# Second feed-forward block of the first column group: half or whole width for the last down projection, with the matching running counts of Pool's residual adds

A Trainium2 kernel in raw Bass, reviewed for correctness before it was run.

## The reference

~~~python
import jax, jax.numpy as jnp
from jax import lax
import numpy as np
D_MODEL = 1024
BATCH = 1
SEQ = 1024
DEPTH = 1
DEC_BATCH = 1
DEC_SEQ = 32
PAST_LEN = 512
CHUNK = 64
D_MIX = D_MODEL
D_CONV = D_MIX // 2
CONV_W = 3
N_HEADS = 8
HEAD_DIM = (D_MIX - D_CONV) // N_HEADS
N_KV_HEADS = 2
GROUP = N_HEADS // N_KV_HEADS
IDX_HEADS = 8
IDX_DIM = 64
TOPK_MAX = 256
Q_BLOCK = 128
N_MEM = 256
MEM_HEADS = 4
MEM_HEAD_DIM = D_MODEL // MEM_HEADS
D_FF = 2816
ALPHA = (2.0 * DEPTH) ** 0.25
BETA = (8.0 * DEPTH) ** -0.25
LN_EPS = 1e-5
MIX_SPLITS = (D_CONV, D_CONV, D_CONV, N_HEADS * HEAD_DIM, N_KV_HEADS * HEAD_DIM,
              N_KV_HEADS * HEAD_DIM, IDX_HEADS * IDX_DIM, IDX_DIM, IDX_HEADS)
D_MIX_IN = sum(MIX_SPLITS)
kernel_name = "hybrid_conv_dsa_streaming_step"
def _layer_norm(x, g, b):
    xf = x.astype(jnp.float32)
    mu = xf.mean(-1, keepdims=True)
    var = jnp.square(xf - mu).mean(-1, keepdims=True)
    y = (xf - mu) * lax.rsqrt(var + LN_EPS) * g.astype(jnp.float32) + b.astype(jnp.float32)
    return y.astype(x.dtype)
def _swiglu(x, w_gate, w_up, w_down):
    return (jax.nn.silu(x @ w_gate) * (x @ w_up)) @ w_down
def _dsa_attention(q, k, v, qi, ki, wi, q_pos, k_pos, top_k):
    b, t = q.shape[:2]
    qb = min(Q_BLOCK, t)
    nb = t // qb
    k_chunk = k_pos // CHUNK
    gather = jax.vmap(lambda rows, ids: rows[ids])
    def blocks(a):
        return a.reshape((b, nb, qb) + a.shape[2:]).swapaxes(0, 1)
    def one_block(args):
        q_b, qi_b, wi_b, qpos_b = args
        q_chunk = qpos_b // CHUNK
        logits = jnp.einsum('bqhd,bsd->bqsh', qi_b, ki)
        score = jnp.einsum('bqsh,bqh->bqs', jax.nn.relu(logits), wi_b).astype(jnp.float32)
        admissible = k_chunk[None, :] <= q_chunk[:, None]
        score = jnp.where(admissible[None], score, -jnp.inf)
        _, idx = lax.top_k(score, top_k)
        k_sel = gather(k, idx)
        v_sel = gather(v, idx)
        valid = k_chunk[idx] <= q_chunk[None, :, None]
        s = jnp.einsum('bqhgd,bqkhd->bqhgk', q_b, k_sel).astype(jnp.float32) * (HEAD_DIM ** -0.5)
        s = jnp.where(valid[:, :, None, None, :], s, -jnp.inf)
        p = jax.nn.softmax(s, axis=-1).astype(v.dtype)
        return jnp.einsum('bqhgk,bqkhd->bqhgd', p, v_sel)
    out = lax.map(one_block, (blocks(q), blocks(qi), blocks(wi), q_pos.reshape(nb, qb)))
    return out.swapaxes(0, 1).reshape(q.shape)
def _mem_attention(x, mem_k, mem_v, w_q, w_o):
    b, t, _ = x.shape
    q = (x @ w_q).reshape(b, t, MEM_HEADS, MEM_HEAD_DIM)
    s = jnp.einsum('bthd,bmhd->bhtm', q, mem_k).astype(jnp.float32) * (MEM_HEAD_DIM ** -0.5)
    p = jax.nn.softmax(s, axis=-1).astype(mem_v.dtype)
    o = jnp.einsum('bhtm,bmhd->bthd', p, mem_v).reshape(b, t, MEM_HEADS * MEM_HEAD_DIM)
    return o @ w_o
def _layer(x, conv_prev, k_past, v_past, ik_past, mem_k, mem_v, pos0, top_k, p):
    b, t, _ = x.shape
    x = _layer_norm(ALPHA * x + 0.5 * _swiglu(x, p['ffn1_gate'], p['ffn1_up'], p['ffn1_down']),
                    p['ln1_g'], p['ln1_b'])
    proj = x @ p['w_mix_in']
    h, gate_b, gate_c, q, k, v, qi, ki, wi = jnp.split(
        proj, np.cumsum(MIX_SPLITS)[:-1].tolist(), axis=-1)
    u = gate_c * h
    u_pad = jnp.concatenate([conv_prev, u], axis=1)
    w = p['conv_w']
    conv = sum(w[j] * u_pad[:, j:j + t] for j in range(CONV_W))
    y_conv = gate_b * conv
    new_conv = u_pad[:, -(CONV_W - 1):]
    q = q.reshape(b, t, N_KV_HEADS, GROUP, HEAD_DIM)
    k = k.reshape(b, t, N_KV_HEADS, HEAD_DIM)
    v = v.reshape(b, t, N_KV_HEADS, HEAD_DIM)
    qi = qi.reshape(b, t, IDX_HEADS, IDX_DIM)
    wi = wi * ((IDX_HEADS * IDX_DIM) ** -0.5)
    k_all = jnp.concatenate([k_past, k], axis=1)
    v_all = jnp.concatenate([v_past, v], axis=1)
    ki_all = jnp.concatenate([ik_past, ki], axis=1)
    q_pos = pos0 + jnp.arange(t)
    k_pos = jnp.arange(k_all.shape[1])
    y_attn = _dsa_attention(q, k_all, v_all, qi, ki_all, wi, q_pos, k_pos, top_k)
    y_attn = y_attn.reshape(b, t, N_HEADS * HEAD_DIM)
    mix = jnp.concatenate([y_conv, y_attn], axis=-1) @ p['w_mix_out']
    x = _layer_norm(ALPHA * x + mix, p['ln2_g'], p['ln2_b'])
    x = _layer_norm(ALPHA * x + _mem_attention(x, mem_k, mem_v, p['w_mem_q'], p['w_mem_o']),
                    p['ln3_g'], p['ln3_b'])
    x = _layer_norm(ALPHA * x + 0.5 * _swiglu(x, p['ffn2_gate'], p['ffn2_up'], p['ffn2_down']),
                    p['ln4_g'], p['ln4_b'])
    return x, new_conv, k, v, ki
def setup_inputs(seed: int = 0) -> dict:
    key = jax.random.key(seed)
    ks = iter(jax.random.split(key, 40))
    f32 = jnp.float32
    def nrm(shape, scale=1.0):
        return jax.random.normal(next(ks), shape, f32) * scale
    def gain():
        return 1.0 + nrm((DEPTH, D_MODEL), 0.05)
    def bias():
        return nrm((DEPTH, D_MODEL), 0.02)
    return {
        "x_prompt": nrm((BATCH, SEQ, D_MODEL)),
        "x_sample": nrm((DEC_BATCH, DEC_SEQ, D_MODEL)),
        "cache_conv": nrm((DEPTH, DEC_BATCH, CONV_W - 1, D_CONV)),
        "cache_k": nrm((DEPTH, DEC_BATCH, PAST_LEN, N_KV_HEADS, HEAD_DIM)),
        "cache_v": nrm((DEPTH, DEC_BATCH, PAST_LEN, N_KV_HEADS, HEAD_DIM)),
        "cache_idx_k": nrm((DEPTH, DEC_BATCH, PAST_LEN, IDX_DIM)),
        "cache_mem_k": nrm((DEPTH, DEC_BATCH, N_MEM, MEM_HEADS, MEM_HEAD_DIM)),
        "cache_mem_v": nrm((DEPTH, DEC_BATCH, N_MEM, MEM_HEADS, MEM_HEAD_DIM)),
        "mem_prompt": nrm((BATCH, N_MEM, D_MODEL)),
        "ffn1_gate": nrm((DEPTH, D_MODEL, D_FF), D_MODEL ** -0.5),
        "ffn1_up": nrm((DEPTH, D_MODEL, D_FF), D_MODEL ** -0.5),
        "ffn1_down": nrm((DEPTH, D_FF, D_MODEL), BETA * D_FF ** -0.5),
        "ln1_g": gain(), "ln1_b": bias(),
        "w_mix_in": nrm((DEPTH, D_MODEL, D_MIX_IN), D_MODEL ** -0.5),
        "conv_w": nrm((DEPTH, CONV_W, D_CONV), CONV_W ** -0.5),
        "w_mix_out": nrm((DEPTH, D_MIX, D_MODEL), BETA * D_MIX ** -0.5),
        "ln2_g": gain(), "ln2_b": bias(),
        "w_mem_q": nrm((DEPTH, D_MODEL, MEM_HEADS * MEM_HEAD_DIM), D_MODEL ** -0.5),
        "w_mem_k": nrm((DEPTH, D_MODEL, MEM_HEADS * MEM_HEAD_DIM), D_MODEL ** -0.5),
        "w_mem_v": nrm((DEPTH, D_MODEL, MEM_HEADS * MEM_HEAD_DIM), D_MODEL ** -0.5),
        "w_mem_o": nrm((DEPTH, MEM_HEADS * MEM_HEAD_DIM, D_MODEL), BETA * D_MODEL ** -0.5),
        "ln3_g": gain(), "ln3_b": bias(),
        "ffn2_gate": nrm((DEPTH, D_MODEL, D_FF), D_MODEL ** -0.5),
        "ffn2_up": nrm((DEPTH, D_MODEL, D_FF), D_MODEL ** -0.5),
        "ffn2_down": nrm((DEPTH, D_FF, D_MODEL), BETA * D_FF ** -0.5),
        "ln4_g": gain(), "ln4_b": bias(),
    }
def reference(x_prompt, x_sample, cache_conv, cache_k, cache_v, cache_idx_k, cache_mem_k, cache_mem_v,
              mem_prompt, ffn1_gate, ffn1_up, ffn1_down, ln1_g, ln1_b, w_mix_in, conv_w, w_mix_out,
              ln2_g, ln2_b, w_mem_q, w_mem_k, w_mem_v, w_mem_o, ln3_g, ln3_b,
              ffn2_gate, ffn2_up, ffn2_down, ln4_g, ln4_b):
    b_p, t_p, _ = x_prompt.shape
    top_k_prompt = min(TOPK_MAX, t_p // 4)
    top_k_sample = min(TOPK_MAX, (cache_k.shape[2] + x_sample.shape[1]) // 4)
    past = cache_k.shape[2]
    y_p, y_s = x_prompt, x_sample
    conv_p, k_p, v_p, ik_p, mk_p, mv_p = [], [], [], [], [], []
    conv_s, k_s, v_s, ik_s = [], [], [], []
    for l in range(DEPTH):
        p = dict(ffn1_gate=ffn1_gate[l], ffn1_up=ffn1_up[l], ffn1_down=ffn1_down[l],
                 ln1_g=ln1_g[l], ln1_b=ln1_b[l], w_mix_in=w_mix_in[l], conv_w=conv_w[l],
                 w_mix_out=w_mix_out[l], ln2_g=ln2_g[l], ln2_b=ln2_b[l],
                 w_mem_q=w_mem_q[l], w_mem_o=w_mem_o[l], ln3_g=ln3_g[l], ln3_b=ln3_b[l],
                 ffn2_gate=ffn2_gate[l], ffn2_up=ffn2_up[l], ffn2_down=ffn2_down[l],
                 ln4_g=ln4_g[l], ln4_b=ln4_b[l])
        mem_k = (mem_prompt @ w_mem_k[l]).reshape(b_p, N_MEM, MEM_HEADS, MEM_HEAD_DIM)
        mem_v = (mem_prompt @ w_mem_v[l]).reshape(b_p, N_MEM, MEM_HEADS, MEM_HEAD_DIM)
        dt = x_prompt.dtype
        y_p, c_new, k_new, v_new, ik_new = _layer(
            y_p, jnp.zeros((b_p, CONV_W - 1, D_CONV), dt),
            jnp.zeros((b_p, 0, N_KV_HEADS, HEAD_DIM), dt), jnp.zeros((b_p, 0, N_KV_HEADS, HEAD_DIM), dt),
            jnp.zeros((b_p, 0, IDX_DIM), dt), mem_k, mem_v, 0, top_k_prompt, p)
        conv_p.append(c_new); k_p.append(k_new); v_p.append(v_new); ik_p.append(ik_new)
        mk_p.append(mem_k); mv_p.append(mem_v)
        y_s, c_new, k_new, v_new, ik_new = _layer(
            y_s, cache_conv[l], cache_k[l], cache_v[l], cache_idx_k[l],
            cache_mem_k[l], cache_mem_v[l], past, top_k_sample, p)
        conv_s.append(c_new); k_s.append(k_new); v_s.append(v_new); ik_s.append(ik_new)
    return (y_p, y_s,
            jnp.stack(conv_p), jnp.stack(k_p), jnp.stack(v_p), jnp.stack(ik_p),
            jnp.stack(mk_p), jnp.stack(mv_p),
            jnp.stack(conv_s), jnp.stack(k_s), jnp.stack(v_s), jnp.stack(ik_s))
_drawn_inputs = setup_inputs
def setup_inputs(seed=0):
    import zlib
    import numpy as np
    out = dict(_drawn_inputs(seed))
    spreads = {}
    factors = {'ln2_b': 2.865, 'ln3_b': 2.827, 'ln4_b': 2.93}
    for name, (base, spread) in spreads.items():
        noise = np.random.default_rng([zlib.crc32(name.encode()), seed]).standard_normal(out[name].shape)
        drawn = base * np.exp(spread * noise) if base else spread * noise
        out[name] = __import__('jax').numpy.asarray(drawn.astype(out[name].dtype))
    for name, factor in factors.items():
        out[name] = (out[name] * factor).astype(out[name].dtype)
    return out
~~~

## The kernel before

This version passed the check below.

Parts that the change does not touch are left out, as marked.

~~~python
from contextlib import ExitStack
import concourse.bass as bass
from concourse import mybir
F32 = mybir.dt.float32
F32R = mybir.dt.float32r
ALU = mybir.AluOpType
ACT = mybir.ActivationFunctionType
AX_X = mybir.AxisListType.X
P = 128
D = 1024
KD = D // P
F = 2816
SEQ = 1024
DEC = 32
PAST = 512
HALF = SEQ // 2
SKEYS = PAST + DEC
CHUNK = 64
DH = 64
HEADS = 8
N_MEM = 256
DCONV = 512
KC = DCONV // P
GC = HALF + DEC
EPS = 1e-5
ALPHA = 2.0 ** 0.25
ATT_SCALE = DH ** -0.5
MEM_SCALE = 256.0 ** -0.5
WI_SCALE = (8 * 64) ** -0.5
TAKEN = -3.0e38
CLOSED = -2.0e38
CUT = -2.5e38
FAR = -1.0e30
DVE_LOW = [0, 7]
POOL_LOW = [1, 2, 3, 4, 5, 6]
MEAN_AT, POWER_AT = 288, 296
FFN_PARTS = [(0, 6), (6, 8), (14, 8)]
RING = 4
class Group:
    def __init__(self, index):
        self.index = index
        self.sample = index == 1
        self.cols = HALF + (DEC if self.sample else 0)
        self.tiles = [(128 * t, 128) for t in range(4)] + ([(HALF, DEC)] if self.sample else [])
        self.halves = [(0, 256), (256, self.cols - 256)]
        self.half_tiles = [[0, 1], [2, 3] + ([4] if self.sample else [])]
    def stat_cols(self, h):
        return [min(self.tiles[t][0], self.cols - P) for t in self.half_tiles[h]]
GROUPS = [Group(0), Group(1)]
def score_tiles(g):
    if not g.sample:
        return [(2, 128, 384, 32), (3, 128, 512, 32)]
    return [(t, 128, 128 * (5 + t), 32) for t in range(4)] + [(4, DEC, SKEYS, (SKEYS // 4) // 8)]
# ... lines 54 to 65 left out
SCORE_AT = {}
# ... lines 67 to 71 left out
SCORE_COLS = _at
OFF_H, OFF_B, OFF_C = 0, DCONV, 2 * DCONV
OFF_Q = 3 * DCONV
OFF_K = OFF_Q + 512
OFF_V = OFF_K + 128
OFF_QI = OFF_V + 128
OFF_KI = OFF_QI + 512
KIW = 72
MIX_TILES = [("kiw", 0, OFF_KI, KIW), ("k", 0, OFF_K, 128), ("v", 0, OFF_V, 128)]
# ... lines 81 to 89 left out
class Product:
    def __init__(self, p, tile, name, j, g, half, nk, rows):
# ... lines 92 to 94 left out
        self.turn = p // 2
        self.col, self.w = (0, g.cols if g else N_MEM) if half is None else g.halves[half]
        if half is None and self.w > 512:
            self.parts = [(256, 0, 256), (512, 256, self.w - 256)]
        else:
# ... lines 100 to 104 left out
        self.tell()
    def tell(self, which=0, after_norm=None, norm=None, kind="", f=0, part=0):
        self.which, self.after_norm, self.norm = which, after_norm, norm
        self.kind, self.f, self.part = kind, f, part
class Plan:
# ... lines 110 to 115 left out
    def add(self, tile, name, j, g, half, nk, rows=P):
        pr = Product(len(self.products), tile, name, j, g, half, nk, rows)
        self.products.append(pr)
        return pr
    def stage(self, name, g, tiles, nk, blocks, **facts):
        made, k = [], 0
        base = len(self.weights)
        self.weights += [(*src, nk) for src, _, _ in tiles]
        while k < len(tiles):
            halves = blocks(k)
            size = min(RING, len(tiles) - k) if halves else 1
            for half in (0, 1) if halves else (None,):
                for i in range(size):
                    src, j, more = tiles[k + i]
                    pr = self.add(base + k + i, name, j, g, half, nk, src[2])
                    pr.tell(**facts, **more)
                    made.append(pr)
            k += size
        return made
    def ffn(self, which, g, after_norm, norm):
        made = []
        for part, (f0, nf) in enumerate(FFN_PARTS):
            tiles = [((f"ffn{which}_{kind}", P * f, P, 0), f, dict(kind=kind, f=f - f0, part=part))
                     for f in range(f0, f0 + nf) for kind in ("gate", "up")]
            split = part == 0 and after_norm is not None
            ups = self.stage("ffn", g, tiles, KD, lambda k: split and k < RING, which=which,
                             after_norm=after_norm if split else None)
            for pr in ups:
                if pr.kind == "up":
                    self.events += 1
                    pr.event = self.events
                    self.hidden_done[which, g.index, part, pr.f, pr.half] = self.events
                    for half in (0, 1) if pr.half is None else ():
                        self.hidden_done[which, g.index, part, pr.f, half] = self.events
                    if pr.half is not None:
                        self.hidden_done[which, g.index, part, pr.f, None] = self.events
            final = part == len(FFN_PARTS) - 1
            tiles = [((f"ffn{which}_down", P * d, P, f0), d, dict(kind="down", part=part)) for d in range(KD)]
            downs = self.stage("ffn", g, tiles, nf, lambda k: final, which=which,
                               norm=norm if final else None)
            made += ups + downs
        return made
    def square(self, name, weight, g, **facts):
        tiles = [((weight, P * j, P, 0), j, {}) for j in range(KD)]
        return self.stage(name, g, tiles, KD, lambda k: True, **facts)
def norm_strands(made, following, norm, alpha):
    last = [pr for pr in made if pr.half == 1][-4:]
    for h, four in ((0, last), (1, [pr for pr in following if pr.half == 0][:4])):
        def at(i, where, *steps):
            (four[i].mid if where == "mid" else four[i].end).extend([("norm", norm, h, s) for s in steps])
        at(0, "mid", 0)
        if four[0].pair:
            at(1, "mid", 1)
        else:
            at(0, "end", 1)
        at(1, "end", 2, 3)
        at(2, "mid", 4, 5)
        at(2, "end", 6)
        at(3, "mid", 7, 8)
        at(3, "end", 9, 10)
        if alpha:
            at(3, "end", 11)
def memory_strands(memq, memo):
    where = [(p, w) for p in memq[5:] + memo[:4] for w in ("mid", "end")][1:]
    starts = {(0, 0): 0, (1, 0): 6, (0, 1): 13, (1, 1): 21}
    for (h, q), at in starts.items():
# ... lines 182 to 189 left out
def make_plan():
# ... lines 191 to 194 left out
    tiles = [((f"w_mem_{'kv'[j // KD]}", P * (j % KD), P, 0), j, {}) for j in range(2 * KD)]
    segments.append(("memkv", None, plan.stage("memkv", None, tiles, KD, lambda k: False)))
    def front(g, norm):
        ffn = plan.ffn(1, g, None, norm)
        tiles = [(("w_mix_in", c0, m, 0), j, dict(kind=kind, f=i)) for j, (kind, i, c0, m) in enumerate(MIX_TILES)]
        mix = plan.stage("mix", g, tiles, KD, lambda k: k < RING, after_norm=norm)
        pair_up(mix)
        norm_strands(ffn, mix, norm, False)
        if g.index == 1:
            ffn[0].mid.append(("select", 0))
        mix[14].end.append(("tokens",))
        return ffn + mix
    def back(g, norm):
        mixout = plan.square("mixout", "w_mix_out", g, norm=norm)
# ... lines 209 to 212 left out
        memory_strands(memq, memo)
        ffn = plan.ffn(2, g, norm + 1, None)
        pair_up([pr for pr in ffn[:2 * RING]])
        norm_strands(memo, ffn, norm + 1, True)
        if g.index == 0:
            ffn[2 * RING].mid.append(("select", 1))
        else:
            ffn[2 * RING].mid.append(("gains",))
            for t in range(4):
                ffn[12 + 12 * t].end.append(("early", t))
            last = [pr for pr in ffn if pr.half == 1][-4:]
            last[0].end.append(("final", 0))
            last[1].end.append(("final", 1))
            last[3].end.extend([("final", t) for t in (2, 3, 4)])
        return mixout + memq + memo + ffn
    segments.append(("chain", g0, front(g0, 0)))
    segments.append(("idx", g0, []))
    segments.append(("load", g1, []))
    segments.append(("chain", g1, front(g1, 1)))
    segments.append(("idx", g1, []))
    segments.append(("att", g0, []))
    segments.append(("chain", g0, back(g0, 2)))
    segments.append(("att", g1, []))
    segments.append(("chain", g1, back(g1, 4)))
    seen = set()
    for pr in plan.products:
        pr.first = pr.tile not in seen
        seen.add(pr.tile)
    for pr in reversed(plan.products):
        pr.last = pr.tile in seen
        seen.discard(pr.tile)
    return plan
PLAN = make_plan()
NT = len(PLAN.weights)
MEMORY_UNITS = [(0, 0), (1, 0), (0, 1), (1, 1)]
MS_AT, MO_AT = {}, {}
_s = _o = 0
for _g in GROUPS:
    for _h, _q in MEMORY_UNITS:
        MS_AT[_g.index, _h, _q], MO_AT[_g.index, _h, _q] = _s, _o
        _s += len(_g.half_tiles[_h])
        _o += 4 + (len(_g.half_tiles[_h]) == 3)
LOAD_AT = {0: 0, 1: len(load_tiles(GROUPS[0]))}
ATT_AT = {0: 0, 1: len(att_jobs(GROUPS[0]))}
IDX_AT = {0: 0, 1: len(idx_jobs(GROUPS[0]))}
TOK_AT = {0: 0, 1: len(GROUPS[0].tiles)}
FFN_AT = {(1, 0): 0, (1, 1): 1, (2, 0): 2, (2, 1): 3}
EARLY = len(GROUPS[0].tiles)
def half_norm(g, h):
    return g.halves[h]
def encoder_step(nc, ins, outs):
    ctx = ExitStack()
    with ctx:
        at = [(nc.sbuf_base + 31) // 32 * 32]
        def region(size):
            start = at[0]
            at[0] += (size + 31) // 32 * 32
            return start
        def place(name, shape, dtype, offset):
            return nc.alloc_sbuf_tensor_at(name, shape, dtype, offset=offset)
        r_xh = region(KD * GC * 4)
        r_xl = region(KD * GC * 4)
        r_hh = region(KD * GC * 4)
        r_hl = region(KD * GC * 4)
        r_y = region(KD * GC * 4)
        XH = place("XH", [P, KD, GC], F32R, r_xh)
        XL = place("XL", [P, KD, GC], F32R, r_xl)
        HH = place("HH", [P, KD, GC], F32R, r_hh)
        HL = place("HL", [P, KD, GC], F32R, r_hl)
        Y = place("Y", [P, KD, GC], F32, r_y)
        QX = place("QX", [P, KD, GC], F32, r_hh)
        YCH = place("YCH", [P, KC, GC], F32R, r_hl)
        YCL = place("YCL", [P, KC, GC], F32R, r_hl + KC * GC * 4)
        QIS = place("QIS", [P, HEADS, GC], F32R, r_xl)
        QA0 = place("QA0", [P, KC, GC], F32, r_xh)
        KIC = place("KIC", [P, 2, SEQ], F32R, r_xh + KC * GC * 4)
        PT = place("PT", [P, 8, 4, P], F32, r_xl)
        QM = place("QM", [P, KD, GC], F32, r_hh)
        WRAW = place("WRAW", [P, 2, KD, P], F32, region(2 * D * 4))
        WH = place("WH", [P, RING, KD, P], F32R, region(RING * D * 4))
        WL = place("WL", [P, RING, KD, P], F32R, region(RING * D * 4))
        KPA = place("KPA", [P, SEQ], F32, region(SEQ * 4))
        KPB = place("KPB", [P, SEQ], F32, region(SEQ * 4))
        KSA = place("KSA", [P, SKEYS], F32, region(SKEYS * 4))
        KSB = place("KSB", [P, SKEYS], F32, region(SKEYS * 4))
        VP = place("VP", [P, 8, P], F32, region(SEQ * 4))
        VS = place("VS", [P, 5, P], F32, region(5 * P * 4))
        MKT = place("MKT", [P, KD, N_MEM], F32, region(KD * N_MEM * 4))
        MV = place("MV", [P, 2, D], F32, region(2 * D * 4))
        r_kip = region(SEQ * 4)
        KIP = place("KIP", [P, SEQ], F32, r_kip)
        CK = place("CK", [P, 4, 192], F32, r_kip)
        KIS = place("KIS", [P, SKEYS], F32, region(SKEYS * 4))
        r_sc = region(SCORE_COLS * 4)
        SC = place("SC", [P, SCORE_COLS], F32, r_sc)
        QA1 = place("QA1", [P, KC, GC], F32, r_kip)
        assert r_kip + KC * GC * 4 <= r_sc + 4 * SCORE_AT[1, 0]
        MVT = place("MVT", [P, KD, N_MEM], F32, r_sc)
        CMKT = place("CMKT", [P, KD, N_MEM], F32, r_sc + 8192)
        MKTS = place("MKTS", [P, KD, N_MEM], F32, r_sc)
        MVS = place("MVS", [P, 2, D], F32, r_sc + 8192)
        YT = place("YT", [P, 2, KD, P], F32, r_sc)
        YOUT = place("YOUT", [P, 2, D], F32, r_sc + 8192)
        r_a = region(8704)
        r_b = region(10240)
        FG = place("FG", [P, 2, GC], F32, r_a)
        FP_ = place("FP", [P, GC], F32, r_a + 2 * GC * 4)
        KVT = place("KVT", [P, 3, GC], F32, r_a)
        PTM = place("PTM", [P, 2, 2, 288], F32, r_a)
        PM = place("PM", [P, 2, 2, N_MEM], F32, r_a + 4608)
        KISC = place("KISC", [P, 2, SKEYS], F32R, r_a)
        XOUT = place("XOUT", [P, 2, D], F32, r_a)
        CSUM = place("CSUM", [P, GC], F32, r_b)
        QSUM = place("QSUM", [P, GC], F32, r_b + GC * 4)
        SQ = place("SQ", [P, 2, GC], F32, r_b + 2 * GC * 4)
        DIAG = place("DIAG", [P, 3, P], F32, r_b + 4 * GC * 4)
        TOK = place("TOK", [P, 2, 328], F32, r_b)
        HB = place("HB", [P, GC], F32, r_b + 2624)
        UB = place("UB", [P, 548], F32, r_b + 2624 + 2176)
        CB = place("CB", [P, 548], F32, r_b + 2624 + 2176 + 2208)
        RB = place("RB", [P, 4, 512], F32, r_b)
        GB = place("GB", [P, 2, D], F32, r_b)
        XT = place("XT", [P, 4, D], F32, r_a)
        PR = place("PR", [P, 4, 1024], F32, r_a)
        MKTOK = place("MKTOK", [P, 2, D], F32, r_a)
        CMK = place("CMK", [P, 2, D], F32, r_a + 8192)
# ... lines 339 to 343 left out
        MSQ = place("MSQ", [P, 3], F32, region(32))
        VAR = place("VAR", [P, 3], F32, region(32))
        INV = place("INV", [P, 3], F32, region(32))
        GCOL = place("GCOL", [P, 3, KD], F32, region(96))
        BCOL = place("BCOL", [P, 3, KD], F32, region(96))
        DM = place("DM", [P, 256], F32, region(1024))
        WI = place("WI", [P, 5, 8], F32, region(160))
        CW = place("CW", [P, 3, KC], F32, region(64))
        CPREV = place("CPREV", [P, KC, 2], F32, region(32))
        TAILP = place("TAILP", [P, KC, 2], F32, region(32))
        TAILS = place("TAILS", [P, KC, 2], F32, region(32))
        ST = place("ST", [P, 2, 12], F32, region(96))
        MVAR = place("MVAR", [P, 2, 2], F32, region(32))
        VE = place("VE", [P, 2], F32, region(32))
        RSTD = place("RSTD", [P, 2], F32, region(32))
        MHALF = place("MHALF", [P, 1], F32, region(32))
        M8 = place("M8", [P, 8], F32, region(32))
        MX = place("MX", [P, 2, 2], F32, region(32))
        NM = place("NM", [P, 2, 2], F32, region(32))
        RS = place("RS", [P, 2, 2], F32, region(32))
        RR = place("RR", [P, 2, 2], F32, region(32))
        assert at[0] <= nc.sbuf_usable_end, (at[0], nc.sbuf_usable_end)
        LIN = ctx.enter_context(nc.psum_tensor("LIN", [P, 2, 1024], F32))
        TR = ctx.enter_context(nc.psum_tensor("TR", [P, 2, 1024], F32))
        spill_q = [nc.dram_tensor(f"spill_q{i}", [P, KC, GC], F32, kind="Internal").ap() for i in range(2)]
        mem_keys = nc.dram_tensor("mem_keys", [P, KD, N_MEM], F32, kind="Internal").ap()
        spill_y = [nc.dram_tensor(f"spill_y{i}", [P, KD, GC], F32, kind="Internal").ap() for i in range(2)]
        spill_ch = [nc.dram_tensor(f"spill_ch{i}", [P, KC, GC], F32, kind="Internal").ap() for i in range(2)]
        spill_cl = [nc.dram_tensor(f"spill_cl{i}", [P, KC, GC], F32, kind="Internal").ap() for i in range(2)]
        def sem(name):
            return ctx.enter_context(nc.semaphore(name))
# ... lines 375 to 409 left out
        multiplied, hidden_hi, hidden_lo = sem("multiplied"), sem("hidden_hi"), sem("hidden_lo")
        added = sem("added")
        dve_step = sem("dve_step")
        tok_done, tok_read = sem("tok_done"), sem("tok_read")
# ... lines 414 to 453 left out
        def lows_after(g, h, q, o):
            return 8 * g.index + (5 if g.sample and h else 4) * q + o + 1
        def norm_group(norm):
            return GROUPS[(0, 1, 0, 0, 1, 1)[norm]]
# ... lines 458 to 467 left out
        def _(pe):
# ... lines 469 to 473 left out
            def linear(prs):
# ... lines 475 to 481 left out
                for c in range(lead.nk):
# ... lines 483 to 486 left out
                    if lead.kind == "down" and lead.j == 0:
                        pe.wait_ge(hidden_lo, PLAN.hidden_done[lead.which, lead.g.index, lead.part, c, lead.half])
                    if lead.after_norm is not None and lead.pair:
                        low_wait(pe, lead.half, lead.after_norm, c)
# ... lines 491 to 607 left out
            def early(t):
# ... lines 609 to 614 left out
                last.then_inc(fwd_done, 1)
            def final(t):
                g = GROUPS[1]
                col, rows = g.tiles[t]
# ... lines 619 to 650 left out
            for s, (name, g, products) in enumerate(PLAN.segments):
# ... lines 652 to 697 left out
                elif name == "idx":
                    for a, (t, rows, k0, w, h) in enumerate(idx_jobs(g)):
                        k = IDX_AT[g.index] + a
                        kmat = KISC if rows == DEC else KIC
                        pe.wait_ge(keys_lo, 1 if not g.sample else 3 if rows == DEC else 2)
                        pe.wait_ge(query_lo, HEADS * g.index + h + 1)
                        if k >= 4:
# ... lines 705 to 710 left out
                elif name == "att":
# ... lines 712 to 727 left out
                    def turn(a):
                        t, col, rows, keys, kvg, hh = jobs[a]
                        pe.wait_ge(p_ready, s0 + a + 1)
                        alone = keys > 512 or a and jobs[a - 1][3] > 512
                        pe.wait_ge(pt_read, pt0 + a if alone else pt0 + max(a - 1, 0))
                        at_ = 512 * (a % 2) * (keys <= 512)
# ... lines 734 to 765 left out
        def _(act):
# ... lines 767 to 777 left out
            def split_hi(n, after=None):
# ... lines 779 to 781 left out
                act.wait_ge(raw_loaded[n % 2], (n // 2) * 16 + 16)
                if after is not None:
                    act.wait_ge(product, after.p + 1)
                act.activation(WH[:, n % RING, 0:nk, 0:width], WRAW[:, n % 2, 0:nk, 0:width], ACT.Copy).then_inc(hi_split, 1)
# ... lines 786 to 831 left out
            def memory_step(g, h, q, step):
# ... lines 833 to 844 left out
                def turned(i, col, rows):
                    act.wait_ge(mt_done, s0 + i + 1)
                    if o0:
                        act.wait_ge(mo_done, o0)
                    rel = col - g.halves[h][0]
                    act.activation(PTM[:, :, :, rel:rel + rows].rearrange("p a b q -> p (a b) q"),
                                   TR[:, 0, 512:1024].rearrange("p (k q) -> p k q", k=4)[:, :, 0:rows], ACT.Copy)\
                        .then_inc(mt_read, 1)
                def out_hi(o):
                    act.wait_ge(mo_done, o0 + o + 1)
                    c0 = g.halves[h][0]
                    act.activation(HH[:, 4 * q + o, c0:c0 + 256], LIN[:, o % 2, 512:768], ACT.Copy).then_inc(mo_hi, 1)
                if step == 0:
# ... lines 858 to 877 left out
            def tokens(g):
                for t, (col, rows) in enumerate(g.tiles):
# ... lines 880 to 888 left out
                    act.wait_ge(tok_read, k + 1)
                    sfx = "sample" if rows == DEC else "prompt"
                    r0 = 0 if rows == DEC else g.index * HALF + col
                    act.dma_start(outs[f"k_{sfx}"][0, 0, r0:r0 + rows].rearrange("t h d -> t (h d)"),
# ... lines 893 to 899 left out
                    act.wait_ge(fwd_done, t - 1)
                col, rows = GROUPS[0].tiles[t]
                act.dma_start(YT[:, t % 2, :, 0:rows], spill_y[0][:, :, col:col + rows]).then_inc(yt_loaded[t % 2], 16)
            def take_up(strand):
                kind, *what = strand
                if kind == "norm":
                    norm_step(*what)
                elif kind == "memory":
                    memory_step(current[0], *what)
                elif kind == "tokens":
                    tokens(current[0])
                elif kind == "gains":
                    for r, nm in enumerate(("g", "b")):
                        act.dma_start(GB[:, r, :], ins[f"ln4_{nm}"][0:1, :].to_broadcast([P, D])).then_inc(gb_loaded, 16)
                    load_y(0)
                    load_y(1)
                elif kind == "early":
                    t = what[0]
                    act.wait_ge(xt_ready, t + 1)
                    store_out(GROUPS[0], t, YOUT, yout_stored)
                    if t + 2 < EARLY:
                        load_y(t + 2)
                elif kind == "final":
                    t = what[0]
                    act.wait_ge(xt_ready, EARLY + t + 1)
                    store_out(GROUPS[1], t, XOUT, xt_stored)
            def consume_ffn(pr):
                base = 2 * KD * FFN_AT[pr.which, pr.g.index]
                if pr.kind == "gate":
                    if pr.part:
                        act.wait_ge(added, base + KD * pr.part)
                    evac(pr, FG[:, 0, cols(pr)], ACT.Silu).then_inc(product_read[pr.slot], 1)
                elif pr.kind == "up":
                    evac(pr, FG[:, 1, cols(pr)], scale=0.5).then_inc(product_read[pr.slot], 1)
                    act.wait_ge(multiplied, pr.event)
                    act.activation(HH[:, pr.f, cols(pr)], FP_[:, cols(pr)], ACT.Copy).then_inc(hidden_hi, 1)
                elif pr.half is None:
                    a = base + KD * pr.part + pr.j
                    if a >= 2:
                        act.wait_ge(added, a - 1)
                    evac(pr, FG[:, pr.j % 2, cols(pr)]).then_inc(product_read[pr.slot], 1)
                elif pr.norm is not None:
                    statistics(pr)
            def consume_mix(pr):
                g, kind, i, n = pr.g, pr.kind, pr.f, pr.rows
                c0 = g.index * HALF
                if kind in ("kiw", "k", "v"):
                    evac(pr, KVT[0:n, pr.j, cols(pr)]).then_inc(product_read[pr.slot], 1)
                    if pr.half == 0:
                        return
                    act.wait_ge(product_read[pr.slot], pr.turn + 1)
                    if kind == "kiw":
                        for b in (0, 64):
                            move(KIP[b:b + 64, c0:c0 + HALF], KVT[0:64, 0, 0:HALF])
                            if g.sample:
                                move(KIS[b:b + 64, PAST:SKEYS], KVT[0:64, 0, HALF:])
                    if kind == "k":
                        move(KPA[:, c0:c0 + HALF], KVT[:, 1, 0:HALF])
                        for b in (0, 64):
                            move(KPB[b:b + 64, c0:c0 + HALF], KVT[64 - b:128 - b, 1, 0:HALF])
                            if g.sample:
                                move(KSB[b:b + 64, PAST:SKEYS], KVT[64 - b:128 - b, 1, HALF:])
                        if g.sample:
                            move(KSA[:, PAST:SKEYS], KVT[:, 1, HALF:])
                elif kind == "qi":
# ... lines 965 to 997 left out
            def consume(pr):
                if pr.name == "ffn":
                    consume_ffn(pr)
                elif pr.name == "mix":
# ... lines 1002 to 1009 left out
            for s, (name, g, products) in enumerate(PLAN.segments):
# ... lines 1011 to 1030 left out
                elif name in ("memkv", "chain"):
                    if name == "chain" and products[0].name == "mixout" and g.sample:
                        act.dma_start(MKTS[:, :, :], mem_keys[:, :, :]).then_inc(mem_loaded, 16)
                        act.dma_start(MVS[:, :, :], ins["cache_mem_v"][0, 0].rearrange("(b p) h d -> p b (h d)", p=P))\
                            .then_inc(mem_loaded, 16)
                    for prs in paired(products):
# ... lines 1037 to 1044 left out
                        for pr in prs:
                            for strand in pr.end:
                                take_up(strand)
                    if name == "chain" and products[-1].which == 2 and g.sample:
                        for k in range(2):
                            act.wait_ge(yout_stored[k], 16 * ((EARLY + 1 - k) // 2))
# ... lines 1051 to 1076 left out
                elif name == "idx":
# ... lines 1078 to 1086 left out
                    query_high(1)
                    if g.sample:
                        act.activation(KISC[:, 0, :], KIS[:, :], ACT.Copy).then_inc(keys_hi, 1)
                    else:
# ... lines 1091 to 1094 left out
                    for a, (t, rows, k0, w, h) in enumerate(idx_jobs(g)):
# ... lines 1096 to 1101 left out
                        act.activation(RB[0:rows, k % 4, 0:w], LIN[0:rows, (k % 4) // 2, 512 * (k % 2):512 * (k % 2) + w],
                                       ACT.Relu).then_inc(relu_done, 1)
                    if g.sample:
                        with nc.allow_non_contiguous_dma("two rows of the conv input"):
                            for tail, buf in (("prompt", TAILP), ("sample", TAILS)):
                                for i in range(KC):
                                    move(outs[f"conv_{tail}"][0, 0, :, i * P:(i + 1) * P].rearrange("r p -> p r"), buf[:, i, :])
# ... lines 1109 to 1142 left out
        def _(dve):
# ... lines 1144 to 1204 left out
            def statistics(pr):
                h, y = pr.half, Y[:, pr.j, cols(pr)]
                dve.wait_ge(product, pr.p + 1)
                if pr.name == "ffn":
                    last = dve.tensor_tensor(y, in_psum(pr), y, ALU.add)
                else:
# ... lines 1211 to 1269 left out
            def memory_step(g, h, q, step):
# ... lines 1271 to 1287 left out
                def out_lo(o):
                    c0 = g.halves[h][0]
                    dve.wait_ge(mo_hi, o0 + o + 1)
                    dve.tensor_tensor(HL[:, 4 * q + o, c0:c0 + 256], LIN[:, o % 2, 512:768],
# ... lines 1292 to 1313 left out
            def take_up(strand):
# ... lines 1315 to 1321 left out
                elif kind == "early":
# ... lines 1323 to 1325 left out
                    last_norm(t, t, GROUPS[0].tiles[t][1], YOUT, yout_stored)
                elif kind == "final":
                    t = what[0]
                    last_norm(EARLY + t, t, GROUPS[1].tiles[t][1], XOUT, xt_stored)
            def consume_mix(pr):
# ... lines 1331 to 1333 left out
                if kind == "c":
                    before = PLAN.products[pr.p - 1]
                    if g.sample:
                        link(dve.tensor_copy(UB[:, 514:516], CPREV[:, i, :]))
                        link(dve.tensor_copy(UB[:, 0:2], TAILP[:, i, :]))
# ... lines 1339 to 1343 left out
                    wc = 512
                    if g.sample:
                        last = dve.tensor_tensor(UB[:, 516:548], ps[:, 512:544], HB[:, 512:544], ALU.mult)
                        wc = 546
                    last.then_inc(product_read[pr.slot], 1)
                    dve.wait_ge(product_read[pr.slot], pr.turn + 1)
                    if g.sample:
                        dve.tensor_copy(TAILS[:, i, :], UB[:, 546:548])
                    dve.tensor_copy(TAILP[:, i, :], UB[:, 512:514])
                    link(dve.tensor_scalar(CB[:, 0:wc], UB[:, 0:wc], CW[:, 0, i:i + 1], None, ALU.mult))
                    for tap in (1, 2):
                        link(dve.scalar_tensor_tensor(CB[:, 0:wc], UB[:, tap:tap + wc], CW[:, tap, i:i + 1],
                                                      CB[:, 0:wc], ALU.mult, ALU.add))
                elif kind == "b":
                    dve.wait_ge(product, pr.p + 1)
                    last = dve.tensor_tensor(HB[:, 0:512], ps[:, 0:512], CB[:, 0:512], ALU.mult)
                    if g.sample:
                        last = dve.tensor_tensor(HB[:, 512:544], ps[:, 512:544], CB[:, 514:546], ALU.mult)
                    last.then_inc(product_read[pr.slot], 1)
                    dve.wait_ge(yc_hi, q + 1)
                    dve.tensor_tensor(YCL[:, i, 0:g.cols], HB[:, 0:g.cols], YCH[:, i, 0:g.cols].bitcast(F32),
                                      ALU.subtract).then_inc(yc_lo, 1)
            def consume(pr):
                if pr.name == "mix":
                    consume_mix(pr)
                elif pr.norm is not None:
                    statistics(pr)
                elif pr.kind == "down" and pr.half is not None:
                    y = Y[:, pr.j, cols(pr)]
                    if pr.j == 0:
                        dve.wait_ge(added, 2 * KD * (FFN_AT[pr.which, pr.g.index] + 1))
                    dve.wait_ge(product, pr.p + 1)
                    dve.tensor_tensor(y, in_psum(pr), y, ALU.add).then_inc(product_read[pr.slot], 1)
            current = [None]
            for s, (name, g, products) in enumerate(PLAN.segments):
                begin(s)
                current[0] = g
                if name == "load":
                    for t, (src, _, rows, col) in enumerate(load_tiles(g)):
                        if s == 0 and t == 4:
                            first_lows(2)
                        low(LOAD_AT[g.index] + t, col, rows, src == "mem_prompt")
                    if s == 0:
                        first_lows(RING)
                elif name in ("memkv", "chain"):
                    for prs in paired(products):
                        for pr in prs:
                            for strand in pr.mid:
                                take_up(strand)
                        for pr in prs:
                            consume(pr)
                        if name == "memkv":
                            first_lows(prs[0].tile + RING + 1)
                        for pr in prs:
                            for strand in pr.end:
                                take_up(strand)
                elif name == "idx":
                    def query_low(h):
# ... lines 1402 to 1408 left out
                    query_low(0)
                    dve.wait_ge(keys_hi, 2 if g.sample else 1)
                    dve.tensor_tensor(KIC[:, 1, 0:keys], KIP[:, 0:keys], KIC[:, 0, 0:keys].bitcast(F32), ALU.subtract)                        .then_inc(keys_lo, 1)
                    query_low(1)
                    if g.sample:
                        dve.wait_ge(keys_hi, 3)
                        dve.tensor_tensor(KISC[:, 1, :], KIS[:, :], KISC[:, 0, :].bitcast(F32), ALU.subtract)                            .then_inc(keys_lo, 1)
# ... lines 1416 to 1471 left out
        def _(pool):
# ... lines 1473 to 1486 left out
            pool.wait_ge(consts, 2)
            pool.affine_select(out=ident[:, :], in_=ident[:, :], compare_op=ALU.not_equal, fill=1.0, base=0,
                               pattern=[[-1, P]], channel_multiplier=1).then_inc(consts, 1)
            pool.memset(DM[0:CHUNK, 256 - CHUNK:256], FAR).then_inc(masks, 1)
# ... lines 1491 to 1506 left out
            def reload_queries(g):
                move((QA1 if g.sample else QA0)[:, :, 0:g.cols], spill_q[g.index][:, :, 0:g.cols])
            def norm_step(norm, h, step):
                g = norm_group(norm)
# ... lines 1511 to 1521 left out
            def take_up(strand):
# ... lines 1523 to 1525 left out
                elif kind == "early":
                    root(what[0], what[0], GROUPS[0].tiles[what[0]][1])
                elif kind == "final":
                    root(EARLY + what[0], what[0], GROUPS[1].tiles[what[0]][1])
            def statistics(pr):
                h, j = pr.half, pr.j
                if not 1 <= j < KD - 1:
                    return
                pool.wait_ge(product_read[pr.slot], pr.turn + 1)
# ... lines 1535 to 1540 left out
            def consume_ffn(pr):
                if pr.kind == "up":
# ... lines 1543 to 1547 left out
                    pool.wait_ge(hidden_lo, pr.event)
                elif pr.kind == "down" and pr.half is None:
                    if pr.part == 0 and pr.j == 0 and pr.which == 2:
                        for h in range(2):
                            pool.wait_ge(scaled_up[h], pr.g.index + 1)
                    pool.wait_ge(product_read[pr.slot], pr.turn + 1)
                    pool.tensor_tensor(Y[:, pr.j, cols(pr)], FG[:, pr.j % 2, cols(pr)], Y[:, pr.j, cols(pr)], ALU.add)\
                        .then_inc(added, 1)
            for s, (name, g, products) in enumerate(PLAN.segments):
                begin(s)
                if name == "idx":
# ... lines 1559 to 1561 left out
                    move(spill_cl[g.index][:, :, 0:g.cols], YCL[:, :, 0:g.cols].bitcast(F32))
                    if g.sample:
                        reload_queries(GROUPS[0])
                    all_moved()
                elif name == "att":
                    if g.sample:
                        move(spill_y[0][:, :, 0:HALF], Y[:, :, 0:HALF])
                        all_moved()
# ... lines 1570 to 1594 left out
_INS = ["x_prompt", "x_sample", "cache_conv", "cache_k", "cache_v", "cache_idx_k", "cache_mem_k", "cache_mem_v",
# ... lines 1596 to 1598 left out
_OUTS = [("y_prompt", (1, SEQ, D)), ("y_sample", (1, DEC, D)), ("conv_prompt", (1, 1, 2, DCONV)),
# ... lines 1600 to 1602 left out
def kernel(**inputs):
# ... lines 1604 to 1608 left out
    for name in _INS:
        a = _np.ascontiguousarray(inputs[name])
        arrays[f"in_{name}"] = a
        ins[name] = nc.dram_tensor(f"in_{name}", a.shape, mybir.dt.from_np(a.dtype), kind="ExternalInput").ap()
    for name, shape in _OUTS:
        outs[name] = nc.dram_tensor(f"out_{name}", shape, F32, kind="ExternalOutput").ap()
# ... lines 1615 to 1618 left out
~~~

## The change

The last down projection of a feed-forward block was always cut into two column halves so that a following norm could start on half 0 while half 1 was computed. The first group's second block has no norm after it in its chain, because its sum is spilled and normalised later. Its eight last products are therefore made whole, 512 columns wide, and take the existing route of ScalarE evacuation into `FG` followed by a Pool add into `Y`. Since this block now makes 24 Pool adds instead of 16, the uniform base `2 * KD * FFN_AT` is replaced by the explicit table `ADDED_AT`.

~~~diff
--- before.py
+++ after.py
@@ -149,10 +149,11 @@
                         self.hidden_done[which, g.index, part, pr.f, half] = self.events
                     if pr.half is not None:
                         self.hidden_done[which, g.index, part, pr.f, None] = self.events
             final = part == len(FFN_PARTS) - 1
+            halves = final and (norm is not None or g.sample)
             tiles = [((f"ffn{which}_down", P * d, P, f0), d, dict(kind="down", part=part)) for d in range(KD)]
-            downs = self.stage("ffn", g, tiles, nf, lambda k: final, which=which,
+            downs = self.stage("ffn", g, tiles, nf, lambda k: halves, which=which,
                                norm=norm if final else None)
             made += ups + downs
         return made
     def square(self, name, weight, g, **facts):
@@ -255,9 +256,9 @@
 LOAD_AT = {0: 0, 1: len(load_tiles(GROUPS[0]))}
 ATT_AT = {0: 0, 1: len(att_jobs(GROUPS[0]))}
 IDX_AT = {0: 0, 1: len(idx_jobs(GROUPS[0]))}
 TOK_AT = {0: 0, 1: len(GROUPS[0].tiles)}
-FFN_AT = {(1, 0): 0, (1, 1): 1, (2, 0): 2, (2, 1): 3}
+ADDED_AT = {(1, 0): 0, (1, 1): 2 * KD, (2, 0): 4 * KD, (2, 1): 7 * KD}
 EARLY = len(GROUPS[0].tiles)
 def half_norm(g, h):
     return g.halves[h]
 def encoder_step(nc, ins, outs):
@@ -923,9 +924,9 @@
                     t = what[0]
                     act.wait_ge(xt_ready, EARLY + t + 1)
                     store_out(GROUPS[1], t, XOUT, xt_stored)
             def consume_ffn(pr):
-                base = 2 * KD * FFN_AT[pr.which, pr.g.index]
+                base = ADDED_AT[pr.which, pr.g.index]
                 if pr.kind == "gate":
                     if pr.part:
                         act.wait_ge(added, base + KD * pr.part)
                     evac(pr, FG[:, 0, cols(pr)], ACT.Silu).then_inc(product_read[pr.slot], 1)
@@ -1370,9 +1371,9 @@
                     statistics(pr)
                 elif pr.kind == "down" and pr.half is not None:
                     y = Y[:, pr.j, cols(pr)]
                     if pr.j == 0:
-                        dve.wait_ge(added, 2 * KD * (FFN_AT[pr.which, pr.g.index] + 1))
+                        dve.wait_ge(added, ADDED_AT[pr.which, pr.g.index] + 2 * KD)
                     dve.wait_ge(product, pr.p + 1)
                     dve.tensor_tensor(y, in_psum(pr), y, ALU.add).then_inc(product_read[pr.slot], 1)
             current = [None]
             for s, (name, g, products) in enumerate(PLAN.segments):
~~~

## The check

The check is the build for the chip, then a run in the instruction-level simulator with its race detector on. The run must end, and the outputs must be finite and agree with the reference within bounds. The ways it can end:

A. it passes
B. a data race: two accesses to the same memory (SBUF, PSUM or DRAM) that nothing orders, a PSUM bank conflict among them
C. a semaphore race: a wait that different increments can meet, or an increment or clear that is not ordered with a wait and can change what the wait sees
D. deadlock or hang: instructions wait on each other for ever, whether the build finds the cycle, the simulator stops, or the run times out
E. NaN or inf turns up in an output or on the way
F. wrong values: finite, but they differ from the reference by more than the check allows
G. a read of memory that was never written or still holds another tile's data, or an access out of bounds
H. the build refuses the kernel: no space, an operand or instruction that the hardware rules do not allow, or a check of the builder such as low-precision accumulation
I. the chip stops the program with an error

## The review, before the run

**Which products change.** `halves = final and (norm is not None or g.sample)`. Both `ffn(1, g, None, norm)` calls pass a norm, so they stay halved. `ffn(2, g1)` stays halved through `g.sample`. Only `ffn(2, g0)` part 2 changes, from 16 half products to 8 whole ones.

**Counts on `added`.** Program order is (1,0), (1,1), (2,0), (2,1). Pool adds whole downs only, so the blocks contribute 16, 16, 24 and 16. The bases must be 0, 16, 32 and 56, and the table gives 0, `2*KD`, `4*KD`, `7*KD`, which matches.
- In the changed part, ScalarE computes `a = 32 + 16 + j`, running 48..55, and waits for `a - 1`. From j = 2 on, this proves that add `a - 2`, the last reader of the same `FG[:, j % 2]`, is done.
- For (2,1), the first down has a = 56 and waits for 55, which is reachable. The gates of parts 1 and 2 wait for 64 and 72, and the DVE wait is 56 + 16 = 72. The total is 72, so no wait exceeds it.
- For (2,0) the DVE branch needs `pr.half is not None`, so it runs no adds and no wait there.

**Hidden operands.** PE looks up `hidden_done[2, 0, 2, c, None]`. Part 2's ups are whole because `split` needs part 0, so the `None` key is written. Parts 0 and 1 already use this lookup.

**Repeated adds into Y.** The Trainium skill's GPSIMD Engine Reference says consecutive Pool instructions do not order its cores. ScalarE waits for `added >= 48` at part 2's gates. Pool then waits for the later `product_read`, so part 1's adds precede part 2's. Within part 2, each j owns its own column block.

**FG against the gate and up data.** ScalarE waits for `multiplied` at each up, so Pool has finished reading both `FG` rows before the first down overwrites them.

**PSUM.** `GROUPS[0].cols` is 512, so the `w > 512` split is not taken. The product has the form already used by parts 0 and 1 of this block, and 512 fp32 columns fit one bank. Pool reads `FG` in SBUF, never PSUM.

**Slots and turns.** Eight fewer products leave the parity of later p unchanged and move `turn` by 4. Slot, turn, event, first and last all come from the plan. The weight list still gains eight tiles, so the ring phase is unchanged.

**Strands.** `norm_strands`, the pairing of the first eight products and `ffn[2 * RING].mid` touch earlier products. The `half == 1` list in `back` is built only for g1, which stays halved.

**Numerics.** The fp32 partial is copied and added to the same `Y`, with the same operands as the former DVE add. `Y` ends complete before normalisation.

**Least trusted place: the end of this chain into `att` of g1.** Formerly the last write of `Y` was a DVE add that raised `product_read`. Now `product_read` rises at the ScalarE evacuation, and Pool's add follows it. At least two accesses in the next segment then depend on add 56:
- Pool's own `move(spill_y[0][:, :, 0:HALF], Y[:, :, 0:HALF])`.
- Writes of `PR`, which shares `r_a` with the `FG` rows Pool is still reading.

No visible line waits for `added >= 56` there, so `begin(s)`, whose body is left out, or another line left out must cover it. A boundary built only on `product_read`, with no drain of Pool, would leave both accesses racing.

The visible code argues for a full barrier that includes Pool. In `idx`, `RB` overlays `HB`, which DVE reads after its `product_read` increment. Pool's spills end with `all_moved()`, as a boundary that covers compute but not DMA would require. If each engine drains or completes its work before signalling, Pool's last add is covered.

**Leftover names.** Every visible use of `FFN_AT` is replaced. A use in an omitted line would raise a NameError at build, which is unlikely.

Chances: A 0.77, B 0.12, C 0.02, D 0.04, E 0.005, F 0.025, G 0.005, H 0.01, I 0.005.

Forecast: A.

## The result

The version passed the check. It also gave the right result on a Trainium2 chip.

## An earlier try

An earlier version of this change failed with a data race:

~~~text
RaceCondition: Single-core race (core 0)
WRITE(FG_84) without proper synchronization with prior op READ(FG_84) which is Pool instruction #707, but this WRITE is only synchronized with Pool instructions through #706.
Prior Instruction I-26854 :  PL TensorTensor wait:S[product_read0]>=204 out=[dt.float32@Y_53_set:[[4352, 128], [1, 544]]] in=[dt.float32@FG_84_set:[[1088, 128], [1, 544]], dt.float32@Y_53_set:[[4352, 128], [1, 544]]] op=AluOpType.add  update:S[added]++1
Current Instruction I-22097 : ACT Activation wait:S[product]>=409 out=[dt.float32@FG_84_set:[[1088, 128], [1, 544]]] in=[dt.float32@LIN_set+256:[[2048, 128], [1, 544]], 0, 1, 0] func=ActivationFunctionType.Copy  update:S[product_read0]++1
~~~

From that version to this one:

~~~diff
--- before.py
+++ after.py
@@ -251,19 +251,19 @@
 for _g in GROUPS:
     for _h, _q in MEMORY_UNITS:
         MS_AT[_g.index, _h, _q], MO_AT[_g.index, _h, _q] = _s, _o
         _s += len(_g.half_tiles[_h])
         _o += 4 + (len(_g.half_tiles[_h]) == 3)
 LOAD_AT = {0: 0, 1: len(load_tiles(GROUPS[0]))}
 ATT_AT = {0: 0, 1: len(att_jobs(GROUPS[0]))}
 IDX_AT = {0: 0, 1: len(idx_jobs(GROUPS[0]))}
 TOK_AT = {0: 0, 1: len(GROUPS[0].tiles)}
-FFN_AT = {(1, 0): 0, (1, 1): 1, (2, 0): 2, (2, 1): 3}
+ADDED_AT = {(1, 0): 0, (1, 1): 2 * KD, (2, 0): 4 * KD, (2, 1): 7 * KD}
 EARLY = len(GROUPS[0].tiles)
 def half_norm(g, h):
     return g.halves[h]
 def encoder_step(nc, ins, outs):
     ctx = ExitStack()
     with ctx:
         at = [(nc.sbuf_base + 31) // 32 * 32]
         def region(size):
             start = at[0]
@@ -919,19 +919,19 @@
                     act.wait_ge(xt_ready, t + 1)
                     store_out(GROUPS[0], t, YOUT, yout_stored)
                     if t + 2 < EARLY:
                         load_y(t + 2)
                 elif kind == "final":
                     t = what[0]
                     act.wait_ge(xt_ready, EARLY + t + 1)
                     store_out(GROUPS[1], t, XOUT, xt_stored)
             def consume_ffn(pr):
-                base = 2 * KD * FFN_AT[pr.which, pr.g.index]
+                base = ADDED_AT[pr.which, pr.g.index]
                 if pr.kind == "gate":
                     if pr.part:
                         act.wait_ge(added, base + KD * pr.part)
                     evac(pr, FG[:, 0, cols(pr)], ACT.Silu).then_inc(product_read[pr.slot], 1)
                 elif pr.kind == "up":
                     evac(pr, FG[:, 1, cols(pr)], scale=0.5).then_inc(product_read[pr.slot], 1)
                     act.wait_ge(multiplied, pr.event)
                     act.activation(HH[:, pr.f, cols(pr)], FP_[:, cols(pr)], ACT.Copy).then_inc(hidden_hi, 1)
                 elif pr.half is None:
@@ -1366,19 +1366,19 @@
                                       ALU.subtract).then_inc(yc_lo, 1)
             def consume(pr):
                 if pr.name == "mix":
                     consume_mix(pr)
                 elif pr.norm is not None:
                     statistics(pr)
                 elif pr.kind == "down" and pr.half is not None:
                     y = Y[:, pr.j, cols(pr)]
                     if pr.j == 0:
-                        dve.wait_ge(added, 2 * KD * (FFN_AT[pr.which, pr.g.index] + 1))
+                        dve.wait_ge(added, ADDED_AT[pr.which, pr.g.index] + 2 * KD)
                     dve.wait_ge(product, pr.p + 1)
                     dve.tensor_tensor(y, in_psum(pr), y, ALU.add).then_inc(product_read[pr.slot], 1)
             current = [None]
             for s, (name, g, products) in enumerate(PLAN.segments):
                 begin(s)
                 current[0] = g
                 if name == "load":
                     for t, (src, _, rows, col) in enumerate(load_tiles(g)):
                         if s == 0 and t == 4:
~~~

## Which parts matter

Each of these was run through the same check:

- the change without its part at lines 153 to 154 (from `tiles = [((f"ffn{which}_down", P * d, P, f0), d, dict(kind="down", par`) of the kernel before: deadlocked ("DeadlockException: Deadlock detected! / simulate(): machine quiescent with 57 timeline(s) still parked — deadlock: /   core 0 I-16073: parked on DeviceAcquire { device: Engine { engine: PE, component: WAIT_STAGE }, role: OTHER, parts: DeviceParts { mask: 65535, mode: 0 } }")

## Why

**The running count on `added`.** Pool raises `added` once for each whole-width down. With the block's last eight downs made whole, the blocks add 16, 16, 24 and 16. The starts are 0, 16, 32 and 56, the values of `ADDED_AT = {(1, 0): 0, (1, 1): 2 * KD, (2, 0): 4 * KD, (2, 1): 7 * KD}`. Two runs decide that table and products must agree.

**Table too low: the earlier try.** It had the whole-width products but still used `base = 2 * KD * FFN_AT[pr.which, pr.g.index]`. That gives 48 for (2, 1), although 56 adds come before that block.
- At j = 2 of its part 0, ScalarE computes a = 50 and waits for `added` to reach 49. The 56 older adds already satisfy this.
- The race report fits this trip. Both accesses are 544 columns wide, so they belong to group 1. The Pool add has `out=[dt.float32@Y_53_set:[[4352, 128], [1, 544]]]`, which is column block 0, and it reads `FG` row 0. ScalarE's Copy writes the same row.
- The waits name products 406 (`S[product_read0]>=204`, two products per turn) and 408 (`S[product]>=409`). If the mix stage has 23 tiles and `memq` and `memo` have 16 products each, as `mixout` has (those lines are left out), the product count puts j = 0 and j = 2 of that part exactly there.
- In the present version j = 2 has a = 58 and waits for 57, the block's own first add, which is the reader of `FG[:, 0]`.

**Table too high: the run without the stage change.** The downs of (2, 0) were halved again while the table still said 56. Only 48 adds then come before (2, 1).
- In ScalarE's code, `act.wait_ge(added, a - 1)` stands before the `evac` that raises `product_read`. At j = 0 it asks for 55.
- In Pool's code, `pool.wait_ge(product_read[pr.slot], pr.turn + 1)` stands before the add that raises `added`. Adds 49 to 55 are this block's downs j = 0 to 6.
- ScalarE waits for Pool's adds, and Pool waits for the evacuation behind ScalarE's wait. The message names only a parked PE; this cycle follows from the code.

**The other users of the count.** In (2, 1) the gates of parts 1 and 2 wait for 64 and 72, and DVE waits for `ADDED_AT[pr.which, pr.g.index] + 2 * KD`, which is 72. The final total is 72. Changing only one of the two lookups would leave the other engine's waits on `added` 8 too low in (2, 1) (not run).

**Which blocks stay halved.** `halves = final and (norm is not None or g.sample)` keeps both first blocks and (2, 1) in halves. Their statistics and `final` strands depend on `pr.half`. Dropping `g.sample` would leave the list `[pr for pr in ffn if pr.half == 1][-4:]` holding only early gate and up products, and would move eight more adds into (2, 1) (not run).

**Operands and PSUM.** Part 2's ups are whole, so `hidden_done[..., None]` exists. `GROUPS[0].cols` is 512, so the output fits one bank and the `w > 512` split is not taken.

**The end of the chain.** The last write of `Y` is now a Pool add that follows the `product_read` increment. The next segment spills `Y` and, as the layout suggests, writes `PR` over the `FG` region. The pass shows that the race detector found these ordered. The mechanism is not settled, because `begin(s)` and other lines are left out. Whether the change saves time is not shown either.

## On a chip

This version gave the right result on a Trainium2 chip, so that run settles correct output for the conditions it used and nothing about speed. Whether the simulator models Pool's eight cores separately is not shown here: the Trainium skill's "GPSIMD Engine Reference" says consecutive Pool instructions do not order one core against another. In the code the residual adds keep each partition in place, so each core touches only its own partitions there.

## The review in hindsight

The forecast was right. The deciding step was summing the Pool adds per block, "16, 16, 24 and 16", and comparing the bases "0, 16, 32 and 56" with the table. It then carried the count through (2,1): "the first down has a = 56 and waits for 55, which is reachable", and a total of 72. That step covers both neighbouring failures: a base of 48 gives the earlier try's race, and a base of 56 after only 48 adds gives the deadlock.

The review also followed the change to where the chain ends, saw that `product_read` no longer covers the last write of `Y`, and said that the answer lay in lines left out. That was a fair place for its remaining doubt.

One small flaw: under "Repeated adds into Y" it gave the rule about Pool's cores as the reason for ordering these adds. That rule concerns partitions that a different core wrote. Here `Y[:, pr.j, cols(pr)]` is added elementwise on the same partitions, so the wait on `added` at the gates is not needed for that reason. The conclusion was unaffected.

## What to carry to other kernels

When a change moves work onto a path that raises a semaphore counted over the whole kernel, recount the increments of every block and recompute the base of each later block, since the fault can show there rather than in the changed block, as it did here. A base that is too low lets old increments satisfy the wait, which here gave a race on a double-buffered tile. A base that is too high can wait for increments that stand behind the wait itself, which here gave a deadlock.
